# A change to a kernel

A Trainium2 kernel in raw Bass. Each change is traced through the code before it is run; then its result is given, and at the end why.

## The inputs

From the reference program:

~~~python
D_MODEL = 1024
BATCH = 1
SEQ = 512
DEPTH = 1
HEAD_DIM = 64
FOX_HEADS = 8
NSA_HEADS = 8
NSA_KV_GROUPS = 2
NSA_REP = NSA_HEADS // NSA_KV_GROUPS
CMP_BLOCK = 32
CMP_STRIDE = 16
CMP_HIDDEN = 256
SLC_BLOCK = 64
SLC_TOPK = 16
WINDOW = 512
Q_BLOCK = 128
REL_BUCKETS = 32
REL_MAX_DIST = 128
D_FF = 4 * D_MODEL
RMS_EPS = 1e-6
NEG_INF = -1e30
FORCED_SCORE = 1e4
SCALE = HEAD_DIM ** -0.5
FOX_W = FOX_HEADS * HEAD_DIM
NSA_W = NSA_HEADS * HEAD_DIM
KV_W = NSA_KV_GROUPS * HEAD_DIM
IN_SPLITS = (FOX_W, FOX_W, FOX_W, FOX_HEADS,
             NSA_W, KV_W, KV_W, KV_W, KV_W, KV_W, KV_W, 3 * NSA_HEADS,
             D_MODEL, D_MODEL)
IN_WIDTH = sum(IN_SPLITS)
N_META = 16
BLOCK = 128
PAD = BLOCK - N_META
WINDOW_2 = 128
A_HEADS = 8
A_KV_HEADS = 2
A_HEAD_DIM = 64
B_HEADS = 8
B_HEAD_DIM = 64
B_Q_RANK = 256
B_KV_RANK = 128
IDX_HEADS = 4
IDX_DIM = 64
TOPK_MAX = 256
N_BUCKETS = 32
MAX_DISTANCE = 128
TOTAL_HEADS = A_HEADS + B_HEADS
EPS = 1e-6
NEG = -1e30
def setup_inputs(seed=0):
    out = dict(first_inputs(seed))
    for name, value in second_inputs(seed + 1).items():
        if name != "x":
            out[name + "_2"] = value
    return out
def setup_inputs(seed=0):
    import zlib
    import numpy as np
    out = dict(_drawn_inputs(seed))
    spreads = {}
    factors = {'cmp_pe_k': 4.62,
     'b_gates_2': 8.0,
     'q_norm_g_2': 8.0,
     'kv_norm_g_2': 4.542,
     'idx_k_ln_g_2': 4.916,
     'idx_k_ln_b_2': 8.0,
     'sinks_2': 29.869,
     'rel_bias_2': 2.739,
     'ffn_norm_g_2': 3.489}
    for name, (base, spread) in spreads.items():
        noise = np.random.default_rng([zlib.crc32(name.encode()), seed]).standard_normal(out[name].shape)
        drawn = base * np.exp(spread * noise) if base else spread * noise
        out[name] = jnp.asarray(drawn.astype(out[name].dtype))
    for name, factor in factors.items():
        out[name] = (out[name] * factor).astype(out[name].dtype)
    return out
~~~

## The kernel

This version passes the check below. Parts that the changes do not touch are left out, as marked.

~~~python
from contextlib import ExitStack
import numpy as np
import concourse.bass as bass
from concourse import mybir
F = mybir.dt.float32
R = mybir.dt.float32r
BF = mybir.dt.bfloat16
ALU = mybir.AluOpType
ACT = mybir.ActivationFunctionType
AX = mybir.AxisListType
T = 512
NM = 16
TM = T + NM
D = 1024
H = 8
HD = 64
NC = 31
RAW = 4
SPL = 3
# ... lines 20 to 24 left out
NR_ = 672
# ... lines 26 to 60 left out
class Sig:
    def __init__(self, sem, *stages):
        self.sem, self.first, self.stop, n = sem, {}, {}, 0
        for name, count in stages:
            self.first[name] = n
            n += count
            self.stop[name] = n
    def at(self, stage, i=0):
        return self.first[stage] + i + 1
    def end(self, stage):
        return self.stop[stage]
def build(nc, d, out):
    tiles = tile_list()
# ... lines 74 to 94 stand in the diff
        def sem(name):
            return ctx.enter_context(nc.semaphore(name))
# ... lines 97 to 103 stand in the diff
            pass
        WH, WL = zip(*[(sb(f"WH{i}", [128, 1024], R), sb(f"WL{i}", [128, 1024], R)) for i in range(SPL)])
        WR = [sb(f"WR{i}", [128, 1024]) for i in range(RAW)]
        XT = sb("XT", [128, 8 * TM])
        with nc.sbuf_tensor("ARR", [128, 20288], R) as ARR, nc.sbuf_tensor("CTR", [128, 2 * T], R) as CTR:
            pass
        AR = sb("AR", [128, 20288])
        CTX = sb("CTX", [128, 2 * T])
# ... lines 112 to 115 left out
        MH, ML = sb("MH", [128, 8, NM], R), sb("ML", [128, 8, NM], R)
# ... lines 117 to 119 left out
        def bank(i):
            return PSA[:, i, :]
# ... lines 122 to 128 left out
        x3 = XT[:, :].rearrange("p (k t) -> p k t", k=8)
# ... lines 130 to 132 left out
        XKV = [v3(6144 + 1024 * i, 2, 512) for i in range(2)]
# ... lines 134 to 168 left out
        MGH, MGL = ({ph: [ARR[:, c + w + 512 * k:c + w + 512 * k + 512] for k in range(8)] for ph, c in ((1, 11648), (2, 11136))}
                    for w in (0, 4096))
# ... lines 171 to 176 stand in the diff
        MSQ, MGT = v3(18432, 8, NM), v3(18560, 8, NM)
        def places(acc, sq, v, rr, u, rb, n=T):
            return (AR[:, acc:acc + 512], [AR[:, sq + 512 * i:sq + 512 * i + 512] for i in range(3)], AR[:, v:v + n], AR[:, rr:rr + n],
                    AR[:, u:u + n], AR[:, rb:rb + n])
        NP = {"n1": places(8192, 8704, 10240, 10752, 11264, 19360), "nx": places(6400, 7424, 10496, 11024, 11552, 5776, TM)}
        for nm in ("m1", "m2", "fin"):
# ... lines 183 to 185 left out
        RB = {nm: NP[nm][5] for nm in NP}
# ... lines 187 to 227 left out
        hA = (lambda k: Ah[:, k, :], lambda k: Al[:, k, :])
# ... lines 229 to 240 left out
        w_ld = [sem(f"w_ld{i}") for i in range(RAW)]
        w_hi, w_lo, w_lop, w_mm = sem("w_hi"), sem("w_lo"), sem("w_lop"), sem("w_mm")
        k_dv = Sig(sem("k_dv"), ("one", 1), ("ns", 1), ("g52", 1), ("idb", 1))
# ... lines 244 to 250 stand in the diff
        n_nr = Sig(sem("n_nr"), *[(nm, 3) for nm, c in order])
        n_hi = Sig(sem("n_hi"), ("n1", 8), ("m1", 8), ("nx", 8), ("nk", 1), ("nq", 2), ("m2", 8))
        n_lo = Sig(sem("n_lo"), ("n1", 8), ("m1", 8), ("nx", 8), ("nk", 1), ("nq", 2), ("m2", 8))
# ... lines 254 to 256 left out
        n_mp, n_ma, n_md = sem("n_mp"), Sig(sem("n_ma"), ("squares", 1), ("high", 1)), Sig(sem("n_md"), ("gains", 1), ("low", 1), ("var", 1))
        d_rbo, d_rbi = sem("d_rbo"), sem("d_rbi")
        chunks_of = {"nk": 1, "nq": 2}
        v_sq = Sig(sem("v_sq"), ("nk", 1), ("nq", 2))
# ... lines 261 to 280 left out
        h_lo = Sig(sem("h_lo"), *[(nm, b) for nm, a, b in split2])
# ... lines 282 to 285 left out
        m_th = Sig(sem("m_th"), (1, 16), (2, 16))
        g_ev = sem("g_ev")
        g_sc = Sig(sem("g_sc"), ("gates", 16), ("sums", 8))
        d_go, d_gi = [sem(f"d_go{i}") for i in range(5)], [sem(f"d_gi{i}") for i in range(4)]
        m_dv = Sig(sem("m_dv"), (1, 24), ("a", 8), ("b", 8))
# ... lines 291 to 297 stand in the diff
        i_bg, i_ln, i_lr, i_tr, i_sc, i_re, i_dv = (sem("i_bg"), sem("i_ln"), sem("i_lr"), sem("i_tr"), sem("i_sc"),
                                                  sem("i_re"), sem("i_dv"))
# ... lines 300 to 320 left out
        def turned(i):
            qt = units1[i][3]
            X, c0 = turned_at(i // 8, i % 2)
# ... lines 324 to 352 left out
        def turned2(i):
            x, h, qt, n, meta = unit2(i)
            X, c0 = turned2_at(i // 8, i % 2)
# ... lines 356 to 387 left out
            return 3 if t % 4 == 1 else 7
# ... lines 389 to 400 stand in the diff
                        sp.wait_ge(w_mm, mm_no[p])
                n = tiles[j][2]
                sp.dma_start(WR[j % RAW][:, 0:n], d["w"][j, :, 0:n]).then_inc(w_ld[j % RAW], 16)
            sp.dma_start(CST[:, :], d["cst"]).then_inc(d_cst, 16)
            for k in range(4):
                sp.dma_start(x3[:, 2 * k:2 * k + 2, 0:T], d["xT"][:, 2 * k:2 * k + 2, :]).then_inc(d_x[k], 16)
                if k < 2:
                    weights(k)
# ... lines 409 to 433 left out
            for k, (s, n) in ((0, (n_g, 1)), (1, (n_g, 2)), (5, (n_gp, 1)), (2, (n_g, 3)), (3, (n_g, 4)), (6, (n_gp, 2)), (4, (n_g, 5)),
                              (7, (n_gp, 3))):
                sp.wait_ge(s, n)
                sp.dma_start(out[k, :, :], OUT[:, k, :]).then_inc(d_out[k % 2], 16)
            sp.wait_ge(d_out[0], 64)
            sp.wait_ge(d_out[1], 64)
        def tensor_program(pe):
            def mm(o, l, r, start, stop):
                return pe.matmul(o, l, r, start=start, stop=stop)
# ... lines 443 to 449 stand in the diff
                    pe.wait_ge(n_lo.sem, n_lo.at(nm, k))
                return at
            def chunk(ws, src, k, o, nk, last_k=None):
                (wh, wl), (sh, sl) = ws, src
                a, b = wh[:, 128 * k:128 * k + 128], wl[:, 128 * k:128 * k + 128]
                mm(o, a, sh(k), k == 0, False)
                mm(o, a, sl(k), False, False)
                return mm(o, b, sh(k), False, k == nk - 1)
            def feat(j, src, nk, o, ready=None, om=None):
                ws = halves_ready(j)
                for k in range(nk):
                    if ready:
                        ready(k)
                    last = chunk(ws, src, k, o, nk)
                if om is not None:
                    for k in range(nk):
                        last = chunk(ws, (lambda k: MH[:, k, :], lambda k: ML[:, k, :]), k, om, nk)
                last.then_inc(w_mm, 1)
            def feat2(j, src, os, ready, beside=None):
                ws = [halves_ready(j), halves_ready(j + 1)]
# ... lines 470 to 477 left out
            def tokmajor(j, ks, n, base, ready=None, beside=None, meta=False):
                kx = 0
                for q, cnt in enumerate(ks):
                    wh, wl = halves_ready(j + q)
                    for kk in range(cnt):
# ... lines 483 to 487 left out
                        for a in range(5 if meta else 4):
                            h1, l1 = (X[:, kx, 128 * a:128 * a + 128] for X in (Ah, Al)) if a < 4 else (MH[:, kx, :], ML[:, kx, :])
# ... lines 490 to 506 left out
            def low_rank_sums(nm, tmp, width):
                nk = chunks_of[nm]
                pe.wait_ge(v_sq.sem, v_sq.end(nm))
                for i in range(nk):
                    for a in range((width + 127) // 128):
                        c0, c1 = 128 * a, min(128 * a + 128, width)
# ... lines 513 to 535 left out
            def merge1():
                for i in range(8):
# ... lines 538 to 545 left out
                    ws = halves_ready(tid["br", i])
# ... lines 547 to 551 left out
            def sliding_part(o):
                ws = halves_ready(tid["br2a", o // 2])
# ... lines 554 to 562 left out
            def sparse_part(o, ks):
                ws = halves_ready(tid["br2b", o // 2])
# ... lines 565 to 581 left out
            def scores1(i):
                x, h0, br, qt = units1[i]
# ... lines 584 to 683 left out
            def scores2(i):
                x, h0, qt, n, meta = unit2(i)
                q0, o = 128 * qt, [scores2_at(i), scores2_at(i + 1)]
                q = [(QA if x == "A" else QB)[h0 + w][:, q0:q0 + 128] for w in range(2)]
                for w in range(2):
                    if i + w > 2:
                        pe.wait_ge(r_mx, scores2_free(i + w))
                    if x == "A":
                        g, k0 = (h0 + w) // 4, max(q0 - 128, 0)
# ... lines 693 to 770 left out
            def projection(t):
# ... lines 772 to 782 left out
                if what[0] == "v":
                    c0, c1 = (128 * i, 128 * i + 128) if what == "vb" else (T, TM)
# ... lines 785 to 818 left out
            pe.wait_ge(n_v.sem, n_v.end("n1"))
# ... lines 820 to 826 left out
                    pe.wait_ge(n_nr.sem, n_nr.end("n1"))
# ... lines 828 to 844 left out
            for i, name in ((0, "w1k"), (1, "w1v")):
# ... lines 846 to 848 left out
                for tt in range(4):
                    j = tid[name, tt]
                    pe.wait_ge(w_ld[j % RAW], 16 * (j // RAW + 1))
                    for q in range(4):
                        jj = 4 * tt + q
                        last = mm(bank(6 + i)[0:62, 0:256], XP[i][:, 62 * jj:62 * jj + 62],
                                  WR[j % RAW][:, 256 * q:256 * q + 256], jj == 0, jj == 15)
                    last.then_inc(w_mm, 1)
            pe.wait_ge(s_lo.sem, s_lo.end("nq"))
# ... lines 858 to 880 stand in the diff
                    elif q:
                        pe.wait_ge(f_ad, 8 * q)
                    feat(tid["f2", 8 * q + i], hB, 8, bank(i % 2), ready if i == 0 else None)
            pe.wait_ge(n_ma.sem, n_ma.at("high"))
            pe.wait_ge(n_md.sem, n_md.at("low"))
            tokmajor(tid["ik", 0], (5, 3), 196, 2, wait_norm("nx"), lambda: sums("nx"), True)
            feat(tid["iq", 0], hA, 8, bank(1))
            pe.wait_ge(n_nr.sem, n_nr.end("nx"))
            in_columns(RB["nx"], TM)
            feat(tid["iq", 1], hA, 8, bank(0))
            pe.wait_ge(n_rd, 2)
            pe.wait_ge(e_a.sem, e_a.end("ik"))
            feat(tid["bkv", 0], hA, 8, bank(6), om=bank(7)[:, 0:NM])
            pe.wait_ge(e_d.sem, e_d.at("ik", 3))
# ... lines 895 to 907 left out
            for n, (qt, h) in enumerate(index_of):
# ... lines 909 to 921 left out
                if n % 2 == 0:
                    ws = halves_ready(gate_tile(g))
# ... lines 924 to 949 left out
            ws = halves_ready(tid["uq", 0])
# ... lines 951 to 968 left out
            for ci, n in enumerate(SIZES2):
# ... lines 970 to 984 left out
                for i in range(8):
                    if i > 1:
                        pe.wait_ge(u_ad, 8 * ci + i - 1)
                    elif ci:
                        pe.wait_ge(u_ad, 8 * ci)
                    feat(tid["fd", 8 * ci + i], hB, n, bank(6 + i % 2), ready if i == 0 else None)
                f += n
# ... lines 992 to 1008 stand in the diff
                ac.activation(Ah[:, k, :], x3[:, k, 0:T], ACT.Copy, scale=gain[:, k:k + 1]).then_inc(n_hi.sem, 1)
            def square(nm, k, last=True):
                x, (acc, sq) = x3[:, k, 0:T], NP[nm][0:2]
                if k > 3:
                    ac.wait_ge(n_ac.sem, n_ac.at(nm, (k - 4) if nm != "nx" else 2 * (k - 4) + 1))
                if nm == "nx":
                    ac.activation(acc if k == 0 else sq[(k - 1) % 3], x, ACT.Square, scale=gv[5][:, k:k + 1]).then_inc(n_sq.sem, 1)
                    acc, sq = ACC1, SQ1
                ac.activation(acc if k == 0 else sq[(k - 1) % 3], x, ACT.Square).then_inc(n_sq.sem, 1)
# ... lines 1018 to 1024 left out
                ac.wait_ge(n_v.sem, n_v.at(nm, 1 if nm == "nx" else 0))
# ... lines 1026 to 1129 left out
            def projected(t):
                (what, i), b = PROJ_AT[t], bank(piece_bank(t))
                ac.wait_ge(w_mm, piece_no(t))
                if what == "km":
                    for s in range(4):
                        ac.wait_ge(d_go[s], 64 if s < 3 else 48)
                    ac.activation(KBA[:, :, 0:NM], b[:, 0:H * NM].rearrange("p (a c) -> p a c", a=H), ACT.Copy,
                                  scale=1.0).then_inc(h_hi.sem, 1)
# ... lines 1138 to 1171 left out
            def merge2():
# ... lines 1173 to 1178 left out
                outputs(2, "wo2", "m2", gv[3])
            def outputs(ph, wo, nm, gain):
                for i in range(8):
# ... lines 1182 to 1189 stand in the diff
                raw_high("n1", k, gv[0])
                if k == 1:
                    split_to(1)
                if k in (3, 5):
                    square("n1", k - 3)
                    square("n1", k - 2)
            split_to(2)
            for k in range(4, 8):
                square("n1", k)
# ... lines 1199 to 1238 left out
            for i, name in ((0, "w1k"), (1, "w1v")):
                result(tid[name, 3])
                if i:
                    ac.wait_ge(c_hp, 1)
                ac.activation(UU, bank(6 + i)[0:62, 0:256], ACT.Tanh, scale=0.5).then_inc(c_th, 1)
# ... lines 1244 to 1272 stand in the diff
                        square("nx", i)
            log_table()
            split_to(tid["iq", 0])
            root("nx")
            split_to(tid["bkv", 0])
            rr = NP["nx"][3][:, 0:T]
            ac.wait_ge(n_nr.sem, n_nr.end("nx"))
            ac.wait_ge(n_v.sem, n_v.end("nx"))
# ... lines 1281 to 1284 left out
            ac.wait_ge(e_d.sem, e_d.at("ik", 3))
# ... lines 1286 to 1297 left out
            ac.wait_ge(n_lo.sem, n_lo.end("nx"))
# ... lines 1299 to 1367 left out
            for ci, n in enumerate(SIZES2):
# ... lines 1369 to 1383 left out
                for i in range(8):
                    split_to(tid["fd", 8 * ci + i] + 2)
                    if ci == 2:
                        ac.wait_ge(u_ad, 17 + i)
                        square("fin", i)
# ... lines 1389 to 1392 left out
            root("fin")
# ... lines 1394 to 1409 stand in the diff
                dv.wait_ge(n_hi.sem, n_hi.at(nm, k))
                dv.scalar_tensor_tensor(out=Al[:, k, :], in0=x3[:, k, 0:T], scalar=gain[:, k:k + 1], in1=Ah[:, k, :].bitcast(F),
                                        op0=ALU.mult, op1=ALU.subtract).then_inc(n_lo.sem, 1)
            def variance(nm):
                v = NP[nm][2]
                dv.wait_ge(n_ps.sem, n_ps.end(nm))
                if nm != "nx":
                    dv.tensor_scalar(v, bank(6), 1.0 / D, EPS, ALU.mult, ALU.add).then_inc(n_v.sem, 1)
# ... lines 1418 to 1467 left out
            def top_run(n):
                for m in range(top_at[0], min(top_at[0] + n, 128)):
                    top_at[0] += 1
                    qt, c = top_seq[m]
                    S = AR[:, SCo[qt]:SCo[qt] + SCw[qt]]
# ... lines 1473 to 1680 left out
            def merge2():
# ... lines 1682 to 1693 left out
                outputs(2, "wo2", "m2", d_x2i, gv[3])
            def outputs(ph, wo, nm, d_res, gain):
                for i in range(8):
                    result(tid[wo, i])
                    if i == 0:
                        dv.wait_ge(d_res, 16)
# ... lines 1700 to 1705 stand in the diff
            dv.wait_ge(k_dv.sem, k_dv.at("ns"))
            dv.tensor_tensor(G52, gv[5], gv[2], ALU.mult).then_inc(k_dv.sem, 1)
            dv.tensor_copy(IDB[:, :], ident).then_inc(k_dv.sem, 1)
            for k in range(8):
                raw_low("n1", k, gv[0])
# ... lines 1711 to 1776 left out
            for i, b in enumerate((5, 6)):
                split_to(tid["kv", i] + 2)
                result(tid["kv", i])
                X = XKV[i]
# ... lines 1781 to 1791 left out
            for n, b in enumerate((1, 2, 3, 5)):
# ... lines 1793 to 1797 left out
                if n < 2:
# ... lines 1799 to 1801 left out
                    for jj in range(16):
                        dv.tensor_scalar(XP[n][:, 62 * jj:62 * jj + 62].rearrange("p (g n) -> p g n", g=2),
                                         XKV[n][:, :, 2 * jj:2 * jj + 481:16], pek[:, 16 * n + jj:16 * n + jj + 1], None,
                                         ALU.add).then_inc(c_xp, 1)
            for i in range(2):
                dv.wait_ge(c_th, i + 1)
                dv.scalar_tensor_tensor(out=HP[i], in0=UU, scalar=1.0, in1=bank(6 + i)[0:62, 0:256], op0=ALU.add,
                                        op1=ALU.mult).then_inc(c_hp, 1)
            dv.wait_ge(d_mk, 16)
            dv.wait_ge(d_bf, 128)
            dv.wait_ge(d_bc, 128)
# ... lines 1813 to 1836 stand in the diff
                    if n == 8:
                        dv.wait_ge(n_ma.sem, n_ma.at("high"))
                        dv.tensor_tensor(ML[:, :, :], MGT, MH[:, :, :].bitcast(F), ALU.subtract).then_inc(n_md.sem, 1)
                    if n == 10:
                        dv.wait_ge(n_mp, 1)
                        dv.tensor_scalar(NP["nx"][2][:, T:TM], bank(7)[:, 0:NM], 1.0 / D, EPS, ALU.mult, ALU.add).then_inc(n_md.sem, 1)
# ... lines 1843 to 1849 stand in the diff
            dv.tensor_scalar(CS2[:, 280:296], CS2[:, 280:296], 0.5, None, ALU.mult).then_inc(i_bg, 1)
            dv.memset(LN[:, 4, :], 0.0).then_inc(i_ln, 1)
            split_to(tid["iq", 0])
            variance("nx")
            split_to(tid["iq", 1])
            newton("nx")
            rb = RB["nx"]
            result(tid["iq", 0])
# ... lines 1858 to 1869 left out
            dv.wait_ge(e_d.sem, e_d.at("ik", 0))
# ... lines 1871 to 1873 left out
            dv.wait_ge(e_d.sem, e_d.at("ik", 2))
# ... lines 1875 to 1879 left out
            dv.wait_ge(e_d.sem, e_d.end("ik"))
# ... lines 1881 to 1912 left out
            for n, (qt, h) in enumerate(index_of):
                w = SCw[qt]
                S, r = AR[:, SCo[qt]:SCo[qt] + w], rl[n % 2]
# ... lines 1916 to 1989 left out
                    dv.tensor_tensor(RT[2 * s], bank(b), RB["m2"], ALU.mult).then_inc(u_z, 1)
# ... lines 1991 to 2013 left out
                dv.scalar_tensor_tensor(out=OUT[:, k, :], in0=x3[:, k, 0:T], scalar=gv[4][:, k:k + 1], in1=RB["fin"],
                                        op0=ALU.mult, op1=ALU.mult).then_inc(n_g, 1)
        def pool_program(pl):
            def add_squares(nm):
                pairs = ((NP[nm][0], NP[nm][1]), (ACC1, SQ1))[0:2 if nm == "nx" else 1]
                c, i = len(pairs), 0
                for k in range(1, 7):
                    pl.wait_ge(n_sq.sem, n_sq.at(nm, c * k + c - 1))
                    for acc, sq in pairs:
                        if k > 1:
                            pl.wait_ge(n_ac.sem, n_ac.at(nm, i - c))
# ... lines 2025 to 2031 stand in the diff
                for a in range(8):
                    src = bass.AP(tensor=d["scr"].tensor, offset=c0 * 16 * NR_ + start - 16 * a,
                                  ap=[[NR_ - 1, 16], [16 * NR_, H], [1, width]])
                    pl.dma_start(dst[16 * a:16 * a + 16, :, :], src).then_inc(sem_, 16)
# ... lines 2036 to 2038 left out
            add_squares("n1")
            pl.dma_start(CS2[:, 0:416], d["cs1"]).then_inc(d_cs1, 16)
            pl.dma_start(MK, d["mk"]).then_inc(d_mk, 16)
            pl.wait_ge(n_nr.sem, n_nr.end("n1"))
# ... lines 2043 to 2049 left out
            for a in range(8):
                src = bass.AP(tensor=d["scr2"].tensor, offset=7 - a, ap=[[62, 16], [1000, 4 * H], [1, NC]])
                pl.dma_start(BCF[16 * a:16 * a + 16, :, :], src).then_inc(d_bc, 16)
            pl.wait_ge(n_lo.sem, n_lo.end("n1"))
            pl.wait_ge(n_sq.sem, n_sq.end("n1"))
            pl.wait_ge(d_scr, 16)
            toeplitz(BFX, 0, 143, T, d_bf)
            for i in range(2):
                X = XKV[i]
# ... lines 2059 to 2088 left out
            def reload_root(ph):
                src = bass.AP(tensor=d["rb"].tensor, offset=T * (ph - 1), ap=[[0, 128], [1, T]])
                pl.dma_start(RBG[ph], src).then_inc(d_rbi, 16)
            reload_root(1)
            pl.dma_start(x3[:, :, 0:T], d["xT"]).then_inc(d_xr, 16)
# ... lines 2094 to 2099 stand in the diff
            pl.memset(IQ[64:128, 0:4:2, :], 0.0).then_inc(i_qz, 1)
            pl.memset(IQ[0:64, 1:4:2, :], 0.0).then_inc(i_qz, 1)
            pl.wait_ge(i_qz, 2)
            weights_low(tid["bkv", 0])
            pl.wait_ge(n_nr.sem, n_nr.end("nx"))
            pl.dma_start(d["rb"][1:2, :], RB["nx"][0:1, 0:T]).then_inc(d_rbo, 16)
            weights_low(tid["bq", 0])
            rr, u = NP["nx"][3][:, 0:T], NP["nx"][4][:, 0:T]
# ... lines 2108 to 2168 left out
                pl.tensor_tensor(ZR[s], RT[2 * s], RB["m2"], ALU.mult).then_inc(u_zr, 1)
            add_squares("fin")
            pl.wait_ge(n_nr.sem, n_nr.end("fin"))
            for k in range(5, 8):
                pl.wait_ge(n_xf, k - 4)
                pl.tensor_tensor(OUT[:, k, :], XG[:, k - 5, :], RB["fin"], ALU.mult).then_inc(n_gp, 1)
# ... lines 2175 to 2180 left out
def columns(w, c0, n=128):
# ... lines 2182 to 2196 left out
def layout(a):
    w_in, w2 = a["w_in"][0], a["w_in_2"][0]
    tiles = tile_list()
    pack = np.zeros((len(tiles), 128, 1024), np.float32)
    a2 = np.concatenate([w_in[:, 2440:2568], w_in[:, 2696:2824], w_in[:, 1536:1544], w_in[:, 2824:2848]], axis=1)
    ik = np.concatenate([w2[:, 640:768], w2[:, 1408:1472], w2[:, 1472:1476]], axis=1)
# ... lines 2203 to 2219 left out
        elif name in ("w1k", "w1v"):
# ... lines 2221 to 2223 left out
        elif name in ("br2a", "br2b"):
# ... lines 2225 to 2278 left out
def kernel(**inputs):
# ... lines 2280 to 2284 left out
    d["scr"] = nc.dram_tensor("scr_tmp", (24, 16, NR_), F, kind="Internal").ap()
    d["scr2"] = nc.dram_tensor("scr2_tmp", (31968,), F, kind="Internal").ap()
    d["gt"] = nc.dram_tensor("gt_tmp", (16, 128, T), F, kind="Internal").ap()
    d["rb"] = nc.dram_tensor("rb_tmp", (2, T), F, kind="Internal").ap()
    d["x2"] = nc.dram_tensor("x2_tmp", (128, 8, T), F, kind="Internal").ap()
# ... lines 2290 to 2294 left out
~~~

## The check

Each version is built for the chip and then run in the instruction-level simulator with its race detector on. The run must end, and the outputs must be finite and agree with the reference within bounds. A version can fail by a data race, a semaphore race, a deadlock, NaN or inf, wrong values, a read of memory that it has not written, or a refusal by the build. The simulator fills memory that was never written with NaN and refuses most reads of bytes that still belong to an earlier tile.

## Change 1, to the kernel above

~~~diff
--- before.py
+++ after.py
@@ -74,21 +74,40 @@
     tid = {(name, i): j for j, (name, i, n, split) in enumerate(tiles)}
     pool_lo = ("bkv", "bq", "ak", "aq", "uq", "uk", "uv", "ga2", "gb2")
     results = {"uq": 4, "uk": 9, "uv": 5, "br2a": 2, "br2b": 2}
-    hi_no, lo_no, mm_no, by_hi = {}, {}, {}, {}
+    hi_no, lo_no, mm_no = {}, {}, {}
     n_hi_, n_lo_, n_lop_, n_mm_ = 0, 0, 0, 0
+    pairs = {tid["f1", n]: p for p, n in enumerate(range(2, 32, 2))}
+    firsts = {}
+    last_use = [0] * (2 * SPL + 4)
+    place, free_at, units, stop_of = {}, {}, [], {}
+    n_split = 0
     for j, (name, i, n, split) in enumerate(tiles):
-        n_mm_ += results.get(name, 1)
-        mm_no[j] = n_mm_
-        if split:
-            n_hi_ += 1
-            hi_no[j] = n_hi_
-            by_hi[n_hi_] = j
-            if name in pool_lo:
-                n_lop_ += 1
-                lo_no[j] = n_lop_
-            else:
-                n_lo_ += 1
-                lo_no[j] = n_lo_
+        n_split += split
+        if j in pairs:
+            firsts[j] = (n_hi_, n_lo_, n_lop_, n_mm_)
+            for m in range(7):
+                n_mm_ += 1
+                s = min(range(2 * SPL + 4), key=lambda s: last_use[s])
+                place[j, m], free_at[j, m], last_use[s] = s, last_use[s], n_mm_
+                units.append((j, m))
+            n_hi_, n_lo_, n_lop_ = n_hi_ + 7, n_lo_ + 5, n_lop_ + 2
+        elif j - 1 not in pairs:
+            n_mm_ += results.get(name, 1)
+            if split:
+                p = (n_split - 1) % SPL
+                if name == "f2":
+                    p = min(range(SPL), key=lambda p: max(last_use[2 * p:2 * p + 2]))
+                place[j, 0], free_at[j, 0] = p, max(last_use[2 * p:2 * p + 2])
+                last_use[2 * p:2 * p + 2] = [n_mm_, n_mm_]
+                n_hi_ += 1
+                if name in pool_lo:
+                    n_lop_ += 1
+                else:
+                    n_lo_ += 1
+                units.append((j, 0))
+        if (name, i) == ("wo", 7):
+            last_use[2 * SPL:] = [n_mm_] * 4
+        mm_no[j], hi_no[j], lo_no[j], stop_of[j] = n_mm_, n_hi_, n_lop_ if name in pool_lo else n_lo_, len(units)
     with ExitStack() as ctx:
         def sb(name, shape, dt=F):
             return ctx.enter_context(nc.sbuf_tensor(name, shape, dt))
@@ -97,7 +116,7 @@
         with nc.sbuf_tensor("AHL", [128, 16 * T], F) as AHL:
             pass
         Ah, Al = sb("Ah", [128, 8, T], R), sb("Al", [128, 8, T], R)
-        with nc.sbuf_tensor("BHF", [128, 8, T], F) as BHF:
+        with nc.sbuf_tensor("BHF", [128, 16, T], F) as BHF:
             pass
         Bh, Bl = sb("Bh", [128, 8, T], R), sb("Bl", [128, 8, T], R)
         with nc.sbuf_tensor("WW", [128, 2048 * SPL], F) as WW:
@@ -171,6 +190,16 @@
         GS = [AR[:, 4096 + 512 * i:4608 + 512 * i] for i in range(4)]
         T1 = [AR[:, 6144 + 512 * i:6656 + 512 * i] for i in range(4)]
         RT = [AR[:, 4096 + 512 * i:4608 + 512 * i] for i in range(8)]
+        GX = [BHF[:, k, :] for k in range(8)]
+        TS = [BHF[:, 8 + 2 * k:10 + 2 * k, :].rearrange("p a t -> p (a t)") for k in range(4)]
+        TSH, TSL = ([ARR[:, c + 1024 * k:c + 1024 * k + 1024] for k in range(4)] for c in (0, 4096))
+        WS = [[CTX[:, 0:512], CTX[:, 512:1024], AR[:, 11008:11520]],
+              [AR[:, 13696 + 512 * i:14208 + 512 * i] for i in range(3)]]
+        RF = [AR[:, c:c + 512] for c in (11648, 12672, 10240, 18688)]
+        CU = [[AR[:, c:c + 256] for c in cs] for cs in ((13440, 12160, 12416, 13184), (19712, 10752, 19200, 19456))]
+        RU = [AR[:, c:c + 1024].rearrange("p (a c) -> p a c", a=2)[:, :, 0:256] for c in (11648, 10240)]
+        WPH = [WH[s // 2][:, 512 * (s % 2):512 * (s % 2) + 512] for s in range(2 * SPL)] + [ARR[:, c:c + 512] for c in (8192, 9216, 15744, 16768)]
+        WPL = [WL[s // 2][:, 512 * (s % 2):512 * (s % 2) + 512] for s in range(2 * SPL)] + [ARR[:, c:c + 512] for c in (8704, 9728, 16256, 17280)]
         TH, ZR = ([AR[:, c + 512 * i:c + 512 * i + 512] for i in range(4)] for c in (10240, 12288))
         OUT = v3(0, 8, 512)
         XG = v3(4096, 3, 512)
@@ -244,7 +273,7 @@
         t_mm, t_ev = sem("t_mm"), sem("t_ev")
         order = (("n1", 1), ("m1", 1), ("nx", 2), ("m2", 1), ("fin", 1))
         n_sq = Sig(sem("n_sq"), *[(nm, 8 * c) for nm, c in order])
-        n_ac = Sig(sem("n_ac"), *[(nm, 6 * c) for nm, c in order])
+        n_ac = Sig(sem("n_ac"), ("n1", 6), ("m1", 6), ("weights", 60), ("nx", 12), ("m2", 6), ("fin", 6))
         n_ps = Sig(sem("n_ps"), *[(nm, c) for nm, c in order])
         n_v = Sig(sem("n_v"), *[(nm, 2 * c - 1) for nm, c in order])
         n_r = Sig(sem("n_r"), *[(nm, 2) for nm, c in order])
@@ -291,7 +320,10 @@
         m_hi = Sig(sem("m_hi"), (1, 8), (2, 8))
         m_lo = Sig(sem("m_lo"), (1, 8), (2, 8))
         m_wo = Sig(sem("m_wo"), (1, 8), (2, 8))
-        f_re, f_sq, f_hi, f_lo, f_ad = sem("f_re"), sem("f_sq"), sem("f_hi"), sem("f_lo"), sem("f_ad")
+        f_re, f_hi, f_lo, f_ad = sem("f_re"), sem("f_hi"), sem("f_lo"), sem("f_ad")
+        f_ac = Sig(sem("f_ac"), ("g0", 6), ("h0", 1), ("g6", 1), ("h1", 1), ("g7", 1), ("h2", 2), ("s", 2), ("c", 45))
+        f_dv = Sig(sem("f_dv"), ("d", 4), ("x0", 3), ("l0", 1), ("x1", 3), ("l1", 1), ("x2", 3), ("l2", 1), ("x3", 3), ("l3", 1),
+                   ("c", 75))
         u_z, u_zr, u_th, u_t2, u_t3 = sem("u_z"), sem("u_zr"), sem("u_th"), sem("u_t2"), sem("u_t3")
         u_hi, u_lo, u_ad = sem("u_hi"), sem("u_lo"), sem("u_ad")
         i_iq, i_qz = sem("i_iq"), sem("i_qz")
@@ -389,12 +421,27 @@
         def piece_no(t):
             return mm_no[tid["uv", 0]] - 14 + (t + 1) // 2
         MASK_AT = {20: 0, 21: 1, 22: 2, 23: 3}
+        def part_of(j, m):
+            a, b, S = WR[j % RAW], WR[(j + 1) % RAW], WS[pairs[j] % 2]
+            return ((None, a[:, 0:512]), (1, b[:, 0:512]), (2, S[1]), (None, a[:, 512:1024]), (0, S[0]), (None, b[:, 512:1024]),
+                    (3, S[2]))[m]
+        def free_stop(done, stop):
+            return next((u for u in range(stop) if free_at[units[u]] > done), stop)
+        def pair_stop(j, m):
+            return free_stop(firsts[j][3] + m + 1, stop_of[min(tid["f1", 31], j + 10) if j + 10 <= tid["f1", 31] else tid["ik", 0]])
+        def tile_stop(n):
+            return free_stop(mm_no[tid["f2", n]] - 1, stop_of[tid["f2", n] + (2 if n > 23 else 4 + 7 - n % 8)])
         AQB, UQB = (5, 1, 7, 2), (5, 1, 6, 4)
         def sync_program(sp):
             def weights(j):
                 if j >= RAW:
                     p = j - RAW
-                    if tiles[p][3]:
+                    if p in pairs or p - 1 in pairs:
+                        p -= p not in pairs
+                        sp.wait_ge(w_lo, firsts[p][1] + 5)
+                        sp.wait_ge(w_lop, firsts[p][2] + 1)
+                        sp.wait_ge(n_ac.sem, n_ac.at("weights", 4 * pairs[p] + 3))
+                    elif tiles[p][3]:
                         sp.wait_ge(w_hi, hi_no[p])
                         sp.wait_ge(w_lop if tiles[p][0] in pool_lo else w_lo, lo_no[p])
                     else:
@@ -443,7 +490,7 @@
             def halves_ready(j):
                 pe.wait_ge(w_hi, hi_no[j])
                 pe.wait_ge(w_lop if tiles[j][0] in pool_lo else w_lo, lo_no[j])
-                return WH[(hi_no[j] - 1) % SPL], WL[(hi_no[j] - 1) % SPL]
+                return WH[place[j, 0]], WL[place[j, 0]]
             def wait_norm(nm):
                 def at(k):
                     pe.wait_ge(n_hi.sem, n_hi.at(nm, k))
@@ -858,23 +905,53 @@
             pe.wait_ge(g_dv.sem, g_dv.at("cl", 1))
             attention1()
             merge1()
+            def product(j, m, b, c0, src):
+                c = firsts[j]
+                pe.wait_ge(w_hi, c[0] + m + 1)
+                if m < 5:
+                    pe.wait_ge(w_lo, c[1] + m + 1)
+                else:
+                    pe.wait_ge(w_lop, c[2] + m - 4)
+                ws = WPH[place[j, m]], WPL[place[j, m]]
+                for k in range(4):
+                    last = chunk(ws, src, k, bank(b)[:, c0:c0 + 256], 4)
+                last.then_inc(w_mm, 1)
+            def sums_of(t):
+                return (lambda k: TSH[k][:, 256 * t:256 * t + 256]), (lambda k: TSL[k][:, 256 * t:256 * t + 256])
+            def quarter(k0, c0):
+                return (lambda k: Ah[:, k0 + k, c0:c0 + 256]), (lambda k: Al[:, k0 + k, c0:c0 + 256])
+            def pair1(j):
+                p = pairs[j]
+                if p == 0:
+                    pe.wait_ge(f_re, 2)
+                    pe.wait_ge(f_dv.sem, f_dv.at("l3"))
+                else:
+                    pe.wait_ge(f_dv.sem, f_dv.at("c", 5 * (p - 1) + 1))
+                product(j, 0, 2, 0, quarter(0, 0))
+                product(j, 1, 2, 256, sums_of(2))
+                product(j, 2, 3, 256, sums_of(1))
+                product(j, 3, 3, 0, quarter(4, 0))
+                if p:
+                    pe.wait_ge(f_dv.sem, f_dv.at("c", 5 * (p - 1) + 3))
+                product(j, 4, 4, 256, sums_of(0))
+                product(j, 5, 4, 0, sums_of(3))
+                if p:
+                    pe.wait_ge(f_dv.sem, f_dv.at("c", 5 * (p - 1) + 4))
+                product(j, 6, 5, 0, quarter(4, 256))
             for q in range(4):
-                for i in range(8):
-                    n = 8 * q + i
-                    if n > 3:
-                        pe.wait_ge(f_re, n - 3)
+                for n in range(8 * q, 8 * q + 8, 2):
                     if n == 0:
                         feat2(tid["f1", 0], hA, [bank(2), bank(3)], wait_norm("m1"), lambda: sums("m1"))
-                    elif n > 1:
-                        feat(tid["f1", n], hA, 8, bank(2 + n % 4))
+                    else:
+                        pair1(tid["f1", n])
                     if n == 8:
                         pe.wait_ge(n_ma.sem, n_ma.at("squares"))
                         for k in range(8):
                             last = mm(bank(7)[:, 0:NM], ONE[:, 0:1].to_broadcast([128, 128]), MSQ[:, k, :], k == 0, k == 7)
                         last.then_inc(n_mp, 1)
                 def ready(k, q=q):
-                    pe.wait_ge(f_hi, 8 * q + k + 1)
-                    pe.wait_ge(f_lo, 8 * q + k + 1)
+                    pe.wait_ge(f_hi, 8 * q + k - k % 2 + 2)
+                    pe.wait_ge(f_lo, 8 * q + k - k % 2 + 2)
                 for i in range(8):
                     if i > 1:
                         pe.wait_ge(f_ad, 8 * q + i - 1)
@@ -992,17 +1069,38 @@
             sums("fin")
         def scalar_program(ac):
             split_at = [0]
+            def split_units(stop):
+                while split_at[0] < min(stop, len(units)):
+                    j, m = units[split_at[0]]
+                    split_at[0] += 1
+                    if free_at[j, m]:
+                        ac.wait_ge(w_mm, free_at[j, m])
+                    if j in pairs:
+                        part_high(j, m)
+                        continue
+                    n, p = tiles[j][2], place[j, m]
+                    ac.wait_ge(w_ld[j % RAW], 16 * (j // RAW + 1))
+                    ac.copy(WH[p][:, 0:n], WR[j % RAW][:, 0:n]).then_inc(w_hi, 1)
+            def part_high(j, m):
+                p = pairs[j]
+                s, X = part_of(j, m)
+                if s is None:
+                    jj = j + (m == 5)
+                    ac.wait_ge(w_ld[jj % RAW], 16 * (jj // RAW + 1))
+                else:
+                    ac.wait_ge(n_ac.sem, n_ac.at("weights", 4 * p + s))
+                if place[j, m] == 2 * SPL:
+                    ac.wait_ge(n_ps.sem, n_ps.end("m1"))
+                elif place[j, m] == 2 * SPL + 2:
+                    ac.wait_ge(n_nr.sem, n_nr.end("m1"))
+                ac.copy(WPH[place[j, m]], X).then_inc(w_hi, 1)
             def split_to(J):
-                while split_at[0] <= min(J, len(tiles) - 1):
-                    j = split_at[0]
-                    split_at[0] += 1
-                    if not tiles[j][3]:
-                        continue
-                    n, p = tiles[j][2], (hi_no[j] - 1) % SPL
-                    ac.wait_ge(w_ld[j % RAW], 16 * (j // RAW + 1))
-                    if hi_no[j] > SPL:
-                        ac.wait_ge(w_mm, mm_no[by_hi[hi_no[j] - SPL]])
-                    ac.copy(WH[p][:, 0:n], WR[j % RAW][:, 0:n]).then_inc(w_hi, 1)
+                split_units(stop_of[min(J, len(tiles) - 1)])
+            def product_done(j, m):
+                ac.wait_ge(w_mm, firsts[j][3] + m + 1)
+            def squares1(n):
+                ac.activation(Bh[:, n % 8, :], RF[n % 4], ACT.Square).then_inc(f_hi, 1)
+                ac.activation(RF[n % 4], RF[n % 4], ACT.Square).then_inc(f_ac.sem, 1)
             def result(j, r=0):
                 ac.wait_ge(w_mm, mm_no[j] - results.get(tiles[j][0], 1) + 1 + r)
             def raw_high(nm, k, gain):
@@ -1182,8 +1280,17 @@
                     split_to(tid[wo, i] + 2)
                     ac.wait_ge(m_wo.sem, m_wo.at(ph, i))
                     raw_high(nm, i, gain)
+                    if ph == 1:
+                        ac.activation(GX[i], x3[:, i, 0:T], ACT.Copy, scale=gain[:, i:i + 1]).then_inc(f_ac.sem, 1)
                     square(nm, i)
+                    if ph == 1 and i > 4:
+                        sums_high(i - 5)
+                if ph == 1:
+                    sums_high(3)
                 log_table()
+            def sums_high(k):
+                ac.wait_ge(f_dv.sem, f_dv.at(f"x{k}", 2))
+                ac.copy(TSH[k], TS[k]).then_inc(f_ac.sem, 1)
             ac.wait_ge(d_cst, 16)
             for k in range(8):
                 ac.wait_ge(d_x[k // 2], 16)
@@ -1244,29 +1351,40 @@
             attention1()
             split_to(tid["br", 0])
             merge1()
-            split_to(tid["f1", 2])
+            split_to(tid["f1", 1])
             root("m1")
-            split_to(tid["f1", 3])
+            split_units(stop_of[tid["f1", 1]] + 4)
+            ac.wait_ge(f_dv.sem, f_dv.at("x3", 2))
+            for n in range(2):
+                ac.wait_ge(f_re, n + 1)
+                squares1(n)
+                split_units(stop_of[tid["f1", 1]] + 5 + n)
             for q in range(4):
-                for i in range(8):
-                    n = 8 * q + i
-                    if n > 1:
-                        split_to(tid["f1", n] + 2)
-                    s = 2 * (n % 4)
+                for n in range(max(2, 8 * q), 8 * q + 8, 2):
+                    j = tid["f1", n]
+                    p = pairs[j]
+                    product_done(j, 1)
+                    if p > 1:
+                        ac.wait_ge(f_dv.sem, f_dv.at("c", 5 * (p - 2)))
+                    ac.copy(CU[n // 2 % 2][0], bank(2)[:, 0:256]).then_inc(f_ac.sem, 1)
+                    split_units(pair_stop(j, 1))
+                    product_done(j, 3)
+                    split_units(pair_stop(j, 3))
                     ac.wait_ge(f_re, n + 1)
-                    if n > 3:
-                        ac.wait_ge(f_lo, n - 3)
-                    ac.activation(RT[s + 1], RT[s], ACT.Square).then_inc(f_sq, 1)
-                    if q and i == 0:
-                        result(tid["f2", 8 * q - 1])
-                    ac.activation(Bh[:, i, :], RT[s], ACT.Square).then_inc(f_hi, 1)
-                    if n == 7:
+                    if q and n % 8 == 0:
+                        result(tid["f2", n - 1])
+                    squares1(n + 1)
+                    split_units(pair_stop(j, 5))
+                    ac.wait_ge(f_re, n + 2)
+                    squares1(n)
+                    split_units(pair_stop(j, 6))
+                    if n == 6:
                         ac.wait_ge(d_meta, 16)
                         ac.activation(MSQ, x3[:, :, T:TM], ACT.Square).then_inc(n_ma.sem, 1)
                         ac.wait_ge(n_md.sem, n_md.at("gains"))
                         ac.copy(MH[:, :, :], MGT).then_inc(n_ma.sem, 1)
                 for i in range(8):
-                    split_to(tid["f2", 8 * q + i] + 2)
+                    split_units(tile_stop(8 * q + i))
                     if q == 3:
                         ac.wait_ge(f_ad, 25 + i)
                         raw_high("nx", i, G52)
@@ -1394,16 +1512,21 @@
             with_gain(7)
         def vector_program(dv):
             split_at = [0]
+            def split_units(stop):
+                while split_at[0] < min(stop, len(units)):
+                    j, m = units[split_at[0]]
+                    split_at[0] += 1
+                    if j in pairs and m < 5:
+                        dv.wait_ge(w_hi, firsts[j][0] + m + 1)
+                        s = place[j, m]
+                        dv.tensor_tensor(WPL[s], part_of(j, m)[1], WPH[s].bitcast(F), ALU.subtract).then_inc(w_lo, 1)
+                    elif j not in pairs and tiles[j][0] not in pool_lo:
+                        n, p = tiles[j][2], place[j, m]
+                        dv.wait_ge(w_hi, hi_no[j])
+                        dv.tensor_tensor(WL[p][:, 0:n], WR[j % RAW][:, 0:n], WH[p][:, 0:n].bitcast(F),
+                                         ALU.subtract).then_inc(w_lo, 1)
             def split_to(J):
-                while split_at[0] <= min(J, len(tiles) - 1):
-                    j = split_at[0]
-                    split_at[0] += 1
-                    if not tiles[j][3] or tiles[j][0] in pool_lo:
-                        continue
-                    n, p = tiles[j][2], (hi_no[j] - 1) % SPL
-                    dv.wait_ge(w_hi, hi_no[j])
-                    dv.tensor_tensor(WL[p][:, 0:n], WR[j % RAW][:, 0:n], WH[p][:, 0:n].bitcast(F),
-                                     ALU.subtract).then_inc(w_lo, 1)
+                split_units(stop_of[min(J, len(tiles) - 1)])
             def result(j, r=0):
                 dv.wait_ge(w_mm, mm_no[j] - results.get(tiles[j][0], 1) + 1 + r)
             def raw_low(nm, k, gain):
@@ -1700,6 +1823,28 @@
                     dv.tensor_tensor(x3[:, i, 0:T], bank(i % 2), x3[:, i, 0:T], ALU.add).then_inc(m_wo.sem, 1)
                     split_to(tid[wo, i] + 2)
                     raw_low(nm, i, gain)
+                    if ph == 1:
+                        sums_of_input(i)
+            def gained(i):
+                dv.wait_ge(f_ac.sem, f_ac.at("g0", i) if i < 6 else f_ac.at(f"g{i}"))
+            def sums_low(k):
+                dv.wait_ge(f_ac.sem, f_ac.at(f"h{min(k, 2)}", k // 3))
+                dv.tensor_tensor(TSL[k], TS[k], TSH[k].bitcast(F), ALU.subtract).then_inc(f_dv.sem, 1)
+            def sums_of_input(i):
+                k = i % 4
+                t1, t2, t3, t4 = (TS[k][:, 256 * t:256 * t + 256] for t in range(4))
+                if i < 4:
+                    gained(i)
+                    dv.tensor_tensor(t1, GX[k][:, 256:512], GX[k][:, 0:256], ALU.subtract).then_inc(f_dv.sem, 1)
+                    return
+                if k:
+                    sums_low(k - 1)
+                gained(i)
+                dv.wait_ge(f_dv.sem, f_dv.at("d", k))
+                dv.tensor_tensor(t2, GX[4 + k][:, 256:512], t1, ALU.subtract).then_inc(f_dv.sem, 1)
+                dv.tensor_tensor(t3, GX[4 + k][:, 256:512], GX[k][:, 256:512], ALU.subtract).then_inc(f_dv.sem, 1)
+                dv.wait_ge(f_dv.sem, f_dv.at(f"x{k}", 0))
+                dv.tensor_tensor(t4, GX[4 + k][:, 0:256], t2, ALU.subtract).then_inc(f_dv.sem, 1)
             dv.memset(ONE[:, :], 1.0).then_inc(k_dv.sem, 1)
             dv.memset(NS[:, 0:24], 1.0).then_inc(k_dv.sem, 1)
             dv.wait_ge(d_cst, 16)
@@ -1813,24 +1958,57 @@
             attention1()
             split_to(tid["br", 0])
             merge1()
-            split_to(tid["f1", 2])
+            split_to(tid["f1", 1])
+            sums_low(3)
             variance("m1")
-            split_to(tid["f1", 3])
+            split_units(stop_of[tid["f1", 1]] + 2)
             newton("m1")
+            split_units(stop_of[tid["f1", 1]] + 3)
+            for n in range(2):
+                result(tid["f1", n])
+                dv.scalar_tensor_tensor(out=RF[n], in0=bank(2 + n), scalar=0.0, in1=RB["m1"], op0=ALU.max, op1=ALU.mult).then_inc(f_re, 1)
+            split_units(stop_of[tid["f1", 1]] + 5)
+            def halves(X):
+                return X.rearrange("p (a c) -> p a c", a=2)
+            def twice(X):
+                return X.rearrange("p (a c) -> p a c", a=1).to_broadcast([128, 2, 256])
+            def squares_low(n, squared):
+                dv.wait_ge(f_ac.sem, squared)
+                dv.tensor_tensor(Bl[:, n % 8, :], RF[n % 4], Bh[:, n % 8, :].bitcast(F), ALU.subtract).then_inc(f_lo, 1)
+            for n in range(2):
+                squares_low(n, f_ac.at("s", n))
             for q in range(4):
-                for i in range(8):
-                    n = 8 * q + i
-                    s = 2 * (n % 4)
-                    result(tid["f1", n])
-                    if n > 3:
-                        dv.wait_ge(f_hi, n - 3)
-                    dv.scalar_tensor_tensor(out=RT[s], in0=bank(2 + n % 4), scalar=0.0, in1=RB["m1"], op0=ALU.max,
-                                            op1=ALU.mult).then_inc(f_re, 1)
-                    if n > 1:
-                        split_to(tid["f1", n] + 2)
-                    dv.wait_ge(f_hi, n + 1)
-                    dv.tensor_tensor(Bl[:, i, :], RT[s + 1], Bh[:, i, :].bitcast(F), ALU.subtract).then_inc(f_lo, 1)
-                    if n == 7:
+                for n in range(max(2, 8 * q), 8 * q + 8, 2):
+                    j = tid["f1", n]
+                    p, (c1, u2, u3, u4), first, second = pairs[j], CU[n // 2 % 2], RF[n % 4], RF[n % 4 + 1]
+                    def product_done(m):
+                        dv.wait_ge(w_mm, firsts[j][3] + m + 1)
+                    def added(m):
+                        dv.wait_ge(f_dv.sem, f_dv.at("c", 5 * p + m))
+                    due = pair_stop(j, 1)
+                    split_units(due - 1)
+                    product_done(3)
+                    dv.wait_ge(f_ac.sem, f_ac.at("c", 3 * p))
+                    dv.tensor_tensor(RU[n // 2 % 2], halves(bank(3)), twice(c1), ALU.add).then_inc(f_dv.sem, 1)
+                    split_units(due)
+                    added(0)
+                    dv.tensor_tensor(u3, bank(2)[:, 256:512], u2, ALU.add).then_inc(f_dv.sem, 1)
+                    split_units(pair_stop(j, 3))
+                    product_done(5)
+                    added(1)
+                    dv.tensor_tensor(halves(second), halves(bank(4)), twice(u3), ALU.add).then_inc(f_dv.sem, 1)
+                    dv.tensor_tensor(u4, bank(4)[:, 256:512], u2, ALU.add).then_inc(f_dv.sem, 1)
+                    added(2)
+                    dv.scalar_tensor_tensor(out=second, in0=second, scalar=0.0, in1=RB["m1"], op0=ALU.max, op1=ALU.mult).then_inc(f_re, 1)
+                    product_done(6)
+                    added(3)
+                    dv.tensor_tensor(first[:, 256:512], bank(5)[:, 0:256], u4, ALU.add).then_inc(f_dv.sem, 1)
+                    added(4)
+                    dv.scalar_tensor_tensor(out=first, in0=first, scalar=0.0, in1=RB["m1"], op0=ALU.max, op1=ALU.mult).then_inc(f_re, 1)
+                    squares_low(n + 1, f_ac.at("c", 3 * p + 1))
+                    split_units(pair_stop(j, 5))
+                    squares_low(n, f_ac.at("c", 3 * p + 2))
+                    if n == 6:
                         dv.wait_ge(d_meta, 16)
                         dv.tensor_tensor(MGT, x3[:, :, T:TM], gv[2].rearrange("p (k u) -> p k u", u=1).to_broadcast([128, 8, NM]),
                                          ALU.mult).then_inc(n_md.sem, 1)
@@ -1843,7 +2021,7 @@
                 for i in range(8):
                     result(tid["f2", 8 * q + i])
                     dv.tensor_tensor(x3[:, i, 0:T], bank(i % 2), x3[:, i, 0:T], ALU.add).then_inc(f_ad, 1)
-                    split_to(tid["f2", 8 * q + i] + 2)
+                    split_units(tile_stop(8 * q + i))
                     if q == 3:
                         raw_low("nx", i, G52)
             dv.wait_ge(d_cs2, 16)
@@ -2025,7 +2203,7 @@
                         pl.tensor_tensor(acc, acc, sq[(k - 1) % 3], ALU.add).then_inc(n_ac.sem, 1)
                         i += 1
             def weights_low(j):
-                n, p = tiles[j][2], (hi_no[j] - 1) % SPL
+                n, p = tiles[j][2], place[j, 0]
                 pl.wait_ge(w_hi, hi_no[j])
                 pl.tensor_tensor(WL[p][:, 0:n], WR[j % RAW][:, 0:n], WH[p][:, 0:n].bitcast(F), ALU.subtract).then_inc(w_lop, 1)
             def toeplitz(dst, c0, start, width, sem_):
@@ -2094,6 +2272,35 @@
             pl.dma_start(x3[:, :, T:TM], d["meta"]).then_inc(d_meta, 16)
             pl.dma_start(CS2[:, 0:296], d["cs2"]).then_inc(d_cs2, 16)
             add_squares("m1")
+            def sums_of_weights(j):
+                p, (s1, s2, s4) = pairs[j], WS[pairs[j] % 2]
+                a, b = WR[j % RAW], WR[(j + 1) % RAW]
+                for jj in (j, j + 1):
+                    pl.wait_ge(w_ld[jj % RAW], 16 * (jj // RAW + 1))
+                if p > 1:
+                    pl.wait_ge(w_lo, firsts[of_pair[p - 2]][1] + 5)
+                if p == 1:
+                    pl.wait_ge(w_mm, mm_no[tid["wo", 7]])
+                def summed(s):
+                    pl.wait_ge(n_ac.sem, n_ac.at("weights", 4 * p + s))
+                pl.tensor_tensor(s1, b[:, 0:512], b[:, 512:1024], ALU.add).then_inc(n_ac.sem, 1)
+                pl.tensor_tensor(b[:, 0:512], a[:, 0:512], b[:, 0:512], ALU.subtract).then_inc(n_ac.sem, 1)
+                summed(0)
+                pl.tensor_tensor(s2, s1, a[:, 0:512], ALU.subtract).then_inc(n_ac.sem, 1)
+                summed(2)
+                pl.tensor_tensor(s4, a[:, 512:1024], s2, ALU.subtract).then_inc(n_ac.sem, 1)
+            def part_low(j, m):
+                s = place[j, m]
+                pl.wait_ge(w_hi, firsts[j][0] + m + 1)
+                pl.tensor_tensor(WPL[s], part_of(j, m)[1], WPH[s].bitcast(F), ALU.subtract).then_inc(w_lop, 1)
+            of_pair = sorted(pairs)
+            sums_of_weights(of_pair[0])
+            sums_of_weights(of_pair[1])
+            for p, j in enumerate(of_pair):
+                part_low(j, 5)
+                part_low(j, 6)
+                if p + 2 < len(of_pair):
+                    sums_of_weights(of_pair[p + 2])
             add_squares("nx")
             pl.memset(AVM, 0.0).then_inc(h_z, 1)
             pl.wait_ge(n_ps.sem, n_ps.end("nx"))
~~~

### Trace

1. Hunks in order.
- Tile bookkeeping: weights become `units`. Each of the 15 f1 pairs (n = 2, 4, …, 30) has 7 parts in 10 half-slots.
- `BHF` grows to 16 rows, covering both Bh and Bl.
- New views: GX and TS (in BHF), TSH and TSL (AR 0..8192), WS (CTX, AR 11008..11520, AR 13696..15232), RF, CU, RU, WPH and WPL.
- `n_ac` gains a "weights" stage of 60; `f_sq` goes; `f_ac` and `f_dv` appear.
- Sync: the reuse waits for raw slots change.
- PE: `product` and `pair1` use banks 2..5.
- ACT: `split_units`, `part_high`, `squares1`, GX and `sums_high`.
- DVE: T sums, the pair combination, `squares_low`.
- Pool: `sums_of_weights` and `part_low`.

2. Is the algebra right? With a = (A11, A12) and b = (A21, A22), pool forms s1 = A21+A22, b[0:512] = A11−A21, s2 = s1−A11, s4 = A12−s2. DVE forms t1 = B12−B11, t2 = B22−t1, t3 = B22−B12, t4 = B21−t2. The parts then multiply A11·B11, S3·T3, S2·T2, A12·B21, S1·T1, A22·t4 and S4·B22. `RU` gives M2+M1 (C11) and u2 = M6+M1. Next come u3 = u2+M7, `second` = (M4'+u3, M5+u3), u4 = u2+M5, and first[256:] = M3+u4. This is Winograd's form with the sign carried in t4. RU[1] = 10240.. and 10752.. equals RF[2][0:256] and CU[1][1]; RU[0] equals RF[0][0:256] and CU[0][1]. The algebra holds.

3. Do the stage counts match? `f_ac`: g0..g5, h0, g6, h1, g7, then sums_high(2) and sums_high(3), two squares, 3 per pair. That gives 6+1+1+1+1+2+2+45, as declared. `f_dv`: d is 4; x0, l0, x1, l1, x2, l2, x3 follow, with `sums_low(3)` after merge1; then 5 per pair makes 75. `n_ac`: 4×15 = 60, all from pool, between "m1" and "nx". `f_hi` and `f_lo` arrive as n+1 then n, and `ready` waits for `8 * q + k - k % 2 + 2`, so both members of a pair are in.

4. PSUM. Could the next pair overwrite a bank still being read? Product 0 of pair p waits for `at("c", 5 * (p - 1) + 1)`, the u3 read of bank 2; the ACT copy of bank 2 precedes RU through `f_ac.at("c", 3 * p)`. Bank 3 was read by RU, index 0. Bank 4 waits for index 3 (u4), bank 5 for index 4. The ACT copy starts only after product 1, so PE is out of bank 2. A second `start` in a bank clears bits only, as the Trainium skill's PSUM page states, and the first half is already complete. Closed.

5. RF reuse. Trip n = 2 uses RF[2], RF[3]; n = 4 uses RF[0], RF[1]. Writing RF[0] and RF[1] at n = 4 needs both squares of n = 0 and 1 done. `squares_low(n, f_ac.at("s", n))` waited for them on DVE, and DVE itself is the writer. For middle trips, indices 3p+1 and 3p+2 do the same. The c1 copy waits for `at("c", 5 * (p - 2))`, the RU that read the same CU. Closed.

6. Scratch for the weight sums. `WS[0]` = CTX 0..512, CTX 512..1024 and `AR[:, 11008:11520]`; it serves even p. `s4` is the third: `pl.tensor_tensor(s4, a[:, 512:1024], s2, ALU.subtract)`. What else lives at 11008 while f1 runs? `NP["nx"]` is `places(6400, 7424, 10496, 11024, 11552, 5776, TM)`, and v is `AR[:, v:v + n]` with n = 528, so v = 10496..11024. The meta columns `[:, T:TM]` are 11008..11024. The unchanged line inside the f1 loop writes them:
`if n == 10:` … `dv.tensor_scalar(NP["nx"][2][:, T:TM], bank(7)[:, 0:NM], 1.0 / D, EPS, …).then_inc(n_md.sem, 1)`.
The ranges share 16 columns on all partitions. CU[1][1] = 10752..11008 stops exactly short of them; WS[0][2] does not.

7. Is that write ordered against pool? n = 10 is p = 4, even. S4 of p = 4 has been read by then: DVE passed `product_done(6)`, which follows the high and low copies of part 6. Those reads are closed by that wait.

The next even pair is p = 6 (n = 14), in the same q. Pool runs `sums_of_weights(of_pair[6])` right after `part_low(of_pair[4], 6)`. Its waits are the two loads, `w_lo` at `firsts[of_pair[4]][1] + 5`, and its own n_ac counts. The fifth `w_lo` of pair 4 comes from the low of its part m = 4, which DVE issues before product 4 can run, so before the var write. Nothing makes pool wait for `n_md` "var" there.

8. Could the other direction order it? DVE would have to know that pool's s4 of p = 6 (n_ac "weights" index 27) is done. At n = 10, DVE has run `split_units(pair_stop(j, 5))`. With six products of p = 4 complete and ten half-slots, units reach sixteen past the first of p = 4: seven of p = 4, seven of p = 5, and m = 0, 1 of p = 6. Part 1 of p = 6 implies n_ac index 25 only, not 27. Part 6 of p = 6, the one that waits on s4, lies beyond. The later waits before the store are `f_ac` for a square and `n_mp`, which PE increments at n = 8. So pool's s4 write and DVE's var write are unordered in both directions.

9. Does the order matter to the value as well? Pool writes s4 again for p = 8, 10, 12, 14, each after later `w_lo` counts. The variance of the sixteen meta tokens is therefore overwritten by weight sums before `root("nx")`, which comes after all of f2. Even without the race report, the meta normalisation would take weight sums, possibly negative, in place of a variance. In the version before, RT sat at 4096..8192, and no other printed f1 loop write touched 11008..11024.

10. Remaining places. The nx squares at 7424..8960 overlap TSL and WPH[6], but they run in q = 3 after `f_ad`, which follows every f1 product. WS[1] and the CU/RF areas lie in the old MGH/MGL region. Pool waits for `mm_no[tid["wo", 7]]` at p = 1, and the rest follow f1 results. The first use of slot 6 waits for `n_ps`, and that of slot 8 for `n_nr`; the places of m1 are on left-out lines. BHF at 16 rows matches Bh plus Bl, 32 KiB.

11. Weighing. Combination, banks and counters close. The overlap of `WS[0][2]` with the meta part of `NP["nx"][2]` does not: pool's s4 of pair 6 and DVE's variance store at n = 10 touch AR 11008..11024 with no wait between them. That is met during f1, earlier than the spoiled variance is used. The forecast is a data race, with a wrong or non-finite norm behind it.

Verdict before the run: it fails with a data race (chance of passing: 4 in 100).

### Result

The version deadlocked.

~~~text
DeadlockException: Deadlock detected!
simulate(): machine quiescent with 31 timeline(s) still parked — deadlock:
  core 0 I-11344: parked on SemWait { wait: SyncWait { sync_type: semaphore, id: 130, ant_name: Some("w_mm"), wait_mode: sem_ge_imm, wait_value: Some(85), wait_reg: None }, receive_overhead_ns: 11 }
  core 0 I-14460: parked on SemWait { wait: SyncWait { sync_type: semaphore, id: 231, ant_name: Some("f_re"), wait_mode: sem_ge_imm, wait_value: Some(7), wait_reg: None }, receive_overhead_ns: 8 }
  core 0 I-16360: parked on SemWait { wait: SyncWait { sync_type: semaphore, id: 126, ant_name: Some("w_ld3"), wait_mode: sem_ge_imm, wait_value: Some(320), wait_reg: None }, receive_overhead_ns: 8 }
  core 0 I-266: parked on SemWait { wait: SyncWait { sync_type: semaphore, id: 129, ant_name: Some("w_lop"), wait_mode: sem_ge_imm, wait_value: Some(5), wait_reg: None }, receive_overhead_ns: 0 }
  core 0 I-3825: parked on SemWait { wait: SyncWait { sync_type: semaphore, id: 129, ant_name: Some("w_lop"), wait_mode: sem_ge_imm, wait_value: Some(5), wait_reg: None }, receive_overhead_ns: 29 }
[cut]
~~~

## Trying a fix

The message, whose end is cut, shows a cycle. `w_lop` 5 is the low of part 5 of pair 2: PE's product 5 waits for it, and so does sync before reloading that pair's raw slots. DVE's `w_mm` 85 and ACT's `f_re` 7 wait behind PE. `w_ld3` 320 is tile 79, likely one of pair 3 (n = 8, 9), for which Pool waits in `sums_of_weights(of_pair[p + 2])` at p = 1, before `part_low` of pair 2. Eight f2 tiles lie between pairs 2 and 3, so that load needs pair 2's slots first. The repair must finish a group's lows before summing the next group's weights, at p = 1, 5 and 9. Independently, steps 6 to 9 stand: moving the meta variance store to n = 30 puts it after the last s4.

~~~diff
--- before.py
+++ after.py
@@ -2016,5 +2016,5 @@
                         dv.wait_ge(n_ma.sem, n_ma.at("high"))
                         dv.tensor_tensor(ML[:, :, :], MGT, MH[:, :, :].bitcast(F), ALU.subtract).then_inc(n_md.sem, 1)
-                    if n == 10:
+                    if n == 30:
                         dv.wait_ge(n_mp, 1)
                         dv.tensor_scalar(NP["nx"][2][:, T:TM], bank(7)[:, 0:NM], 1.0 / D, EPS, ALU.mult, ALU.add).then_inc(n_md.sem, 1)
@@ -2300,6 +2300,7 @@
                 part_low(j, 5)
                 part_low(j, 6)
-                if p + 2 < len(of_pair):
-                    sums_of_weights(of_pair[p + 2])
+                for following in {1: (), 2: (p + 1, p + 2)}.get(p % 4, (p + 2,)):
+                    if following < len(of_pair):
+                        sums_of_weights(of_pair[following])
             add_squares("nx")
             pl.memset(AVM, 0.0).then_inc(h_z, 1)
~~~

Pool now writes both lows of pairs 2, 6 and 10 before it waits for a load beyond the f2 tiles; the sums keep their order, so every `n_ac` index stands. At n = 30 the store follows `product_done(6)` of pair 14, the last user of `WS[0][2]`. The counts of `n_md` are unchanged, and bank 7 likely stays free until f2 ends. Aliases on left-out lines, which the deadlock could have hidden, remain the main risk. Chance of passing: 66 in 100.

The patched version passed the check.

The run confirms that Pool no longer blocks ahead of its own lows, and the check reports no further fault; the patched version was not run on a chip. The patch cures the deadlock and gives up the early weight sums of pairs 3, 7 and 11. The later variance store keeps Pool's s4 from overwriting those columns, but no run tested that hunk alone. The body of `tile_list` is left out, so the place of tile 79 and the eight f2 tiles between pairs 2 and 3 are read from the `q` loops, the stop functions and the counts in the message.

## Why change 1 failed

A wait may stand ahead of an increment in one queue only if nothing it awaits depends on that increment. Before the change, f1 lows came from DVE, and Pool's printed `weights_low` waited for `w_hi`, not for a load, so freeing an f1 slot never stood behind a load wait on Pool. A chip would hang too: the Trainium skill's page on debugging hangs lists unsatisfiable semaphore waits as a cause.

The trace in hindsight. Step 7 stopped short, though its list of waits is right. It wrote of `sums_of_weights` that "Its waits are the two loads", looked only at pair 6, and took the loads as certain to arrive. Step 1 listed "the reuse waits for raw slots change", but no later step ran them.

Running Pool from the start against the `q` loop, which takes eight f2 tiles between pairs 2 and 3, and against sync's wait for `firsts[p][2] + 1` on `w_lop`, would have shown that pair 3's loads stand behind a low that Pool has not yet written.

Step 10 is wrong that the CU and RF areas lie in the old MGH/MGL region: `RF[2]` at 10240 and `CU[1][1]` at 10752 start below 11136, the lowest start of `MGH`. That slip has no part in the deadlock. Step 11's ranking fails as well, since Pool never reaches pair 6. The overlap in steps 6 to 8 is in the printed lines, but it would matter only later, and no run shows it.

To carry over. When a change makes one queue prepare work ahead, and load slots are freed by that same queue's later instructions, run the prefetch at every step, block boundaries included, and check that the awaited load needs no release still queued behind the wait, whether directly or through the order of the loading queue.
